# A change to a kernel

A Trainium2 kernel in raw Bass. Each change is traced through the code before it is run; then its result is given, and at the end why.

## The inputs

From the reference program:

~~~python
D_MODEL = 1024
BATCH = 1
SEQ = 512
DEPTH = 1
CHUNK = 64
N_MEM = 256
EPS = 1e-6
ROPE_THETA = 10000.0
NEG = -1e30
A_HEADS = 4
A_DK = 64
A_DV = 2 * A_DK
A_QK_W = A_HEADS * 2 * A_DK
A_WIDTH = A_HEADS * A_DV
Q_BLOCK = 128
B_HEADS = 8
B_DH = 64
B_WIDTH = B_HEADS * B_DH
B_LEFT_CHUNKS = 8
B_MAX_REL = 256
X_HEADS = 4
X_DH = D_MODEL // X_HEADS
D_FF = -(-(8 * D_MODEL) // (3 * 256)) * 256
OFF_QA = 0
OFF_KA = OFF_QA + A_QK_W
OFF_VA = OFF_KA + A_QK_W
OFF_QB = OFF_VA + A_WIDTH
OFF_KB = OFF_QB + B_WIDTH
OFF_VB = OFF_KB + B_WIDTH
OFF_GA = OFF_VB + B_WIDTH
OFF_GB = OFF_GA + D_MODEL
IN_COLS = OFF_GB + D_MODEL
GRID_W = 64
CTX_LEN = 256
D_HYENA = 512
D_GLA = D_MODEL - D_HYENA
GLA_HEADS = 4
GLA_DK = D_GLA // 2
GLA_DV = D_GLA
GLA_HEAD_DK = GLA_DK // GLA_HEADS
GLA_HEAD_DV = GLA_DV // GLA_HEADS
GATE_RANK = 16
GATE_NORMALIZER = 16.0
GLA_CHUNK = 64
SHORT_CONV = 3
FILTER_EMB = 33
FILTER_BANDS = (FILTER_EMB - 1) // 2
FILTER_HIDDEN = 64
FAST_DECAY_PCT = 0.3
def setup_inputs(seed=0):
    out = dict(first_inputs(seed))
    for name, value in second_inputs(seed + 1).items():
        if name != "x":
            out[name + "_2"] = value
    return out
def setup_inputs(seed=0):
    import zlib
    import numpy as np
    out = dict(_drawn_inputs(seed))
    spreads = {}
    factors = {'lam_k1': 3.595,
     'lam_q2': 3.807,
     'rel_bias': 8.0,
     'norm_cross_g': 8.0,
     'norm_mem_g': 6.595,
     'ctx_2': 3.68,
     'c_ctx_2': 4.791,
     'conv_b_2': 3.777,
     'gk_b_fwd_2': 8.0,
     'gk_w_bwd_2': 3.787,
     'gk_b_bwd_2': 8.0,
     'gla_norm_2': 8.0,
     'norm_ffn_g': 5.65,
     'norm_mlp_2': 3.799}
    for name, (base, spread) in spreads.items():
        noise = np.random.default_rng([zlib.crc32(name.encode()), seed]).standard_normal(out[name].shape)
        drawn = base * np.exp(spread * noise) if base else spread * noise
        out[name] = __import__('jax').numpy.asarray(drawn.astype(out[name].dtype))
    for name, factor in factors.items():
        out[name] = (out[name] * factor).astype(out[name].dtype)
    return out
~~~

## The kernel

This version passes the check below. Parts that the changes do not touch are left out, as marked.

~~~python
import collections
from contextlib import ExitStack
import concourse.bass as bass
import numpy as np
from concourse import mybir
ALU = mybir.AluOpType
ACT = mybir.ActivationFunctionType
AX = mybir.AxisListType
F32 = mybir.dt.float32
F32R = mybir.dt.float32r
P = 128
D = 1024
DT = D // P
S = 512
# ... lines 15 to 22 left out
X_HEADS = 4
D_FF = 2816
FT = D_FF // P
# ... lines 26 to 36 left out
EMB, HID = 33, 64
# ... lines 38 to 45 left out
PAIRS = 2
UNFOLD = (("hyp", 6, 0, 2, 8, 0), ("hyp", 10, 1, 3, 2, 1), ("hyp", 7, 6, 4, 3, 4), ("hyp", 11, 7, 5, 6, 5))
# ... lines 48 to 55 stand in the diff
            ("subln_g", 1), ("gla_norm_2", 1), ("hyena_bias_2", 4), ("gk_b_fwd_2", 2),
            ("gk_b_bwd_2", 2), ("c_2", 8), ("c_ctx_2", 8), ("b_ada_2", 48), ("conv_w_2", 36),
# ... lines 58 to 74 left out
class Own:
    def __init__(self, eng, sem):
        self.eng, self.sem, self.n = eng, sem, 0
# ... lines 78 to 80 left out
    def settle(self):
        self.eng.wait_ge(self.sem, self.n)
    def step(self, ins):
        self.mark(ins)
        self.settle()
def build(nc, t, out):
    ctx = ExitStack()
    with ctx:
# ... lines 89 to 96 left out
        def sem(name):
            return ctx.enter_context(nc.semaphore(name))
# ... lines 99 to 108 left out
        acc = place("acc", [P, S])
        tmp = [place(f"tmp{i}", [P, S]) for i in range(4)]
        ident = place("ident", [P, P])
        ones = place("ones", [P, P])
        vec = place("vec", [P, VECS])
        cS = place("cS", [P, DT, 2])
        mod = place("mod", [P, 48, 2])
# ... lines 116 to 122 left out
        ada_part = place("ada_part", [P, S])
        Z = (top[0] + 511) // 512 * 512
        def z(name, kb, shape, dt=F32):
            return place(name, shape, dt, at=Z + int(kb * 1024))
        def hz(name, kb, shape, dt=F32):
            return place(name, shape, dt, at=h_at + int(kb * 1024))
# ... lines 129 to 135 left out
        tok = z("tok", 48, [P, ST, D])
        rope = z("rope", 64, [P, 2, S])
        vecload = z("vecload", 68, [P, 2, P])
        gain_rows = z("gain_rows", 71, [DT, P])
# ... lines 140 to 150 stand in the diff
        attB = [z(f"attB{i}", kb, [P, ST, S]) for i, kb in enumerate((8, 32))]
        pB = [z(f"pB{i}", 96 + 2 * i, [P, S]) for i in range(4)]
# ... lines 153 to 158 left out
        memtok = hz("memtok", 0, [P, 2, D])
        mem_t = [hz(f"mem_t{i}", 8 + i, [P, MEM]) for i in range(2)]
        mem_sq = hz("mem_sq", 10, [P, D])
# ... lines 162 to 173 left out
        ctxtok = z("ctxtok", 88, [P, 2, D])
# ... lines 175 to 231 left out
        yH = hz("yH", 0, [P, DT, S], F32R)
        yL = hz("yL", 16, [P, DT, S], F32R)
        mH = [z(f"mH{i}", 32 * i, [P, DT, S], F32R) for i in range(2)]
        mL = [z(f"mL{i}", 32 * i + 16, [P, DT, S], F32R) for i in range(2)]
        final = z("final", 64, [P, ST, D])
# ... lines 237 to 244 stand in the diff
            v = w.rearrange("(k p) n -> p k n", p=P)[:, k0:k0 + kt, :]
            return lambda i: v[:, :, (i + c0) * P:(i + c0 + 1) * P]
# ... lines 247 to 254 left out
        w_ada = t["w_ada_2"][0].rearrange("(k p) n -> p k n", p=P)
        w_ckv = t["w_ckv"][0]
        gu = t["w_gate_up"][0].rearrange("(k p) n -> p k n", p=P)
# ... lines 258 to 299 left out
        for s_ in stages:
# ... lines 301 to 308 left out
        outs, in_bank, made = 0, {}, collections.Counter()
        parts = [Stage("sa", HT, 2, None), Stage("sb", HT, 2, None, (1, 2, 0))]
        for un in U_:
# ... lines 312 to 325 left out
        def first_u(name):
            return at[name, 0].u
# ... lines 328 to 334 left out
        slab_in = [sem(f"slab_in{i}") for i in range(SLOTS)]
# ... lines 336 to 346 left out
        vec_t, x_t, x_sq, x_c, x_acc, stat_sum, stat_v, stat_r = (
            sem(n) for n in ("vec_t", "x_t", "x_sq", "x_c", "x_acc", "stat_sum",
                             "stat_v", "stat_r"))
        row_kept = sem("row_kept")
        small_ok, rel_moved, r_ok = (sem(n) for n in ("small_ok", "rel_moved", "r_ok"))
        SILU_OK, LAM_EXP = 2, 3
# ... lines 353 to 361 stand in the diff
            ("scored", "maxed", "exped", "normed", "turned", "kept", "pv_done"))
# ... lines 363 to 371 stand in the diff
        mix_high, mem_high, sum_ok, mg_high, o_high, prod_ok, f_high, m_high = (
            sem(n) for n in ("mix_high", "mem_high", "sum_ok", "mg_high", "o_high", "prod_ok", "f_high", "m_high"))
# ... lines 374 to 394 left out
        A_ITEMS, B_ITEMS, C_ITEMS = A_HEADS * ST, B_HEADS * ST, X_HEADS * ST
# ... lines 396 to 398 left out
        def item(g):
            if g < A_ITEMS:
                return "a", g, g // ST, g % ST
            n = g - A_ITEMS
# ... lines 403 to 412 stand in the diff
            k = with_half.index(g)
            return fill_units[k // 2], k % 2
        QUERY_PIECES = (4, 3, 4, 3, 4, 3, 3, 4, 4, 4, 4)
        def cross_some(s_):
            if s_ >= len(QUERY_PIECES):
                return []
            lo = sum(QUERY_PIECES[:s_])
            found = collections.OrderedDict()
            for n in range(lo, lo + QUERY_PIECES[s_]):
# ... lines 422 to 425 left out
        FILL = [(at[name, i], p) for name, i in WEAVE for p in ((0, 1) if name == "hyp" else (None,))]
# ... lines 427 to 429 left out
        PAIR_STEP = [1 + FILL.index((at["uu", HT + k], None)) for k in range(HT)]
        def ended_at(s_):
            un, part = FILL[s_ - 1] if 0 < s_ <= len(FILL) else (None, 0)
            return un if part != 0 else None
        def scaled(n0, k, n):
            return bank((7, 2, 0)[(k - 2) % 3], n) if n0 == 0 and k >= 2 else tmp[k % 3][:, 0:n]
# ... lines 436 to 445 stand in the diff
        @block.sync
# ... lines 447 to 456 stand in the diff
                        sp.wait_ge(low_done, un.u - (SLOTS - 1))
# ... lines 458 to 465 stand in the diff
                if e < SLOTS:
                    load(e, e + 1)
            sp.dma_start(rope[:], t["k_rope"].rearrange("a p s -> p a s")).then_inc(tables_in, 16)
            for k, name in enumerate(("lam_q1", "lam_k1", "lam_q2", "lam_k2")):
                sp.dma_start(lam_parts[:, k, :], t[name][0].partition_broadcast(P)).then_inc(tables_in, 16)
            sp.dma_start(rel_ext[:, 0:REL], t["rel_bias"][0]).then_inc(tables_in, 16)
            load(SLOTS, SLOTS + 2)
            for name, n in VEC_ROWS:
# ... lines 474 to 477 left out
                    src = src.rearrange("a b -> (a b)") if len(src.shape) == 2 else src.rearrange("a b c -> (a b c)")
# ... lines 479 to 488 stand in the diff
                for d, name in enumerate(("gk_w_fwd_2", "gk_w_bwd_2")):
                    at_row = 2 * RANK * f + d * RANK
                    sp.dma_start(gate_raw[at_row:at_row + RANK, d, :], t[name][0]).then_inc(gate_in, 16)
            load(at["ogp", 2].u, first_u("kp"))
            sp.wait_ge(md_ok, 2 * DT)
            sp.dma_start(masks[:], t["k_tri"]).then_inc(gla_in, 16)
            sp.dma_start(reset[:], t["k_reset"]).then_inc(gla_in, 16)
            load(first_u("kp"), len(U_))
            for tt in range(ST):
                if tt % 2:
                    sp.wait_ge(fin_act, tt // 2 + 1)
                else:
                    sp.wait_ge(fin_dve, tt // 2 + 1)
                sp.dma_start(out[0][tt * P:(tt + 1) * P, :], final[:, tt, :]).then_inc(fin_out, 16)
            sp.wait_ge(fin_out, 64)
        @block.gpsimd
        def _(pool):
            pool.memset(ones[:], 1.0).then_inc(const_in, 1)
            for un in U_:
# ... lines 508 to 512 left out
                else:
# ... lines 514 to 519 stand in the diff
                    if un is at[name, i]:
# ... lines 521 to 533 left out
        def _(act):
            own = Own(act, own_a)
            def high(u):
# ... lines 537 to 540 left out
                if u >= SLOTS:
                    act.wait_ge(unit_done, u - SLOTS + 1)
                s_, n = un.stage, width(un.stage)
                if s_.name == "grp":
                    act.activation(quarters(WH[un.slot])[:, :, 0:3, :], three(raw[un.slot]), ACT.Copy).then_inc(high_done, 1)
                    return
                act.activation(WH[un.slot][:, 0:s_.kt, 0:n], raw[un.slot][:, 0:s_.kt, 0:n],
                               ACT.Copy).then_inc(high_done, 1)
# ... lines 549 to 553 left out
            def prep_tile(n0, k, dst):
                act.wait_ge(x_t, n0 + k + 1)
                act.activation(dst, bank(3 + k % 2, MEM), ACT.Copy).then_inc(x_c, 1)
# ... lines 557 to 562 left out
            def side_keep(name, dst):
                act.wait_ge(stat_sum, stat_no[name] + 1)
                act.activation(dst[:], bank(6, MEM), ACT.Copy).then_inc(stat_r, 1)
# ... lines 566 to 602 left out
            act.activation(r[:], bank(7), ACT.Copy).then_inc(r_ok, 1)
# ... lines 604 to 625 left out
            act.activation(cS[:, :, 0], vec[:, VEC_AT["c_2"]:VEC_AT["c_2"] + DT], ACT.Silu).then_inc(small_ok, 1)
            act.activation(cS[:, :, 1], vec[:, VEC_AT["c_ctx_2"]:VEC_AT["c_ctx_2"] + DT], ACT.Silu).then_inc(small_ok, 1)
# ... lines 628 to 631 left out
            def exp_ab(g):
                kind, n, h, qt = item(g)
# ... lines 634 to 646 left out
            def keep_ab(m):
                kind, n, h, qt = item(m)
                act.wait_ge(turned["ab"], m + 1)
                if kind == "a" and h >= 2:
                    act.wait_ge(pv_done["ab"], h - 1)
                if kind == "b" and n >= 1:
                    act.wait_ge(pv_done["ab"], A_HEADS + n // 8)
                dst = (attA if kind == "a" else attB)[h % 2]
                act.activation(dst[:, 0:qt + 1, qt * P:(qt + 1) * P],
                               bank(7, (qt + 1) * P).rearrange("p (t c) -> p t c", c=P),
                               ACT.Copy).then_inc(kept["ab"], 1)
            for g in range(STEPS):
                if g < AB:
                    exp_ab(g)
                un, part = half_at(g)
# ... lines 662 to 669 left out
                if g == AB + 1:
                    act.wait_ge(maxed["ab"], AB)
                    for k in range(4):
                        act.wait_ge(head_n, k + 1)
                        act.activation(yaH[:, k, :], qA[:, k, :], ACT.Copy).then_inc(y_high, 1)
                if g == AB + 2:
                    for k in range(3):
                        act.wait_ge(out_b, k + 1)
                        act.activation(ybH[:, k, :], qB[:, k, :], ACT.Copy).then_inc(y_high, 1)
            act.wait_ge(out_b, 4)
            act.activation(ybH[:, 3, :], qB[:, 3, :], ACT.Copy).then_inc(y_high, 1)
# ... lines 681 to 686 left out
            for i in range(2 * DT):
                j = i // 2 + i % 2 * DT
                act.wait_ge(bank_free, at["gate", j].out + 1)
# ... lines 690 to 696 stand in the diff
                    if k:
                        memory_high(k - 1)
                    act.wait_ge(sum_ok, k + 1)
                    act.activation(mgH[:, k, :], tmp[1 + 2 * (k % 2)][:], ACT.Copy).then_inc(mg_high, 1)
            memory_high(DT - 1)
            root_table()
            side_root("mem", 8)
            def crossed(un):
                if un.i == 0:
                    side_keep("mem", rm)
# ... lines 707 to 720 left out
            def keep_c(m):
                h, qt = m // ST, m % ST
                act.wait_ge(turned["c"], m + 1)
                if h >= 2:
                    act.wait_ge(pv_done["c"], h - 1)
                act.activation(pcT[h % 2][:, :, qt * P:(qt + 1) * P],
                               bank(7, MEM).rearrange("p (t c) -> p t c", c=P), ACT.Copy).then_inc(kept["c"], 1)
            def high_c(h):
                act.wait_ge(pv_done["c"], h + 1)
# ... lines 730 to 732 left out
            for i in range(3):
                high(at["cq", i].u + SLOTS)
            for s_ in range(C_ITEMS + 2):
                if s_ < C_ITEMS:
                    exp_c(s_)
                for un in cross_ended(s_):
                    high(un.u + SLOTS)
# ... lines 740 to 743 left out
            high_c(X_HEADS - 1)
# ... lines 745 to 771 stand in the diff
                if i % 2 == 0:
                    act.wait_ge(bank_free, un.out + 1)
                    act.activation(tmp[i // 2 % 3][:], tmp[i // 2 % 3][:], ACT.Silu).then_inc(silu_done, 1)
# ... lines 775 to 790 stand in the diff
                    act.dma_start(fw[:, 2, :], t["filt_w3_2"][0]).then_inc(filt_in, 16)
                    for k, name in enumerate(("filt_b1_2", "filt_b2_2", "filt_b3_2", "filt_freq_2")):
                        for e in range(2):
                            act.dma_start(fvec[HID * e:HID * e + HID, k:k + 1], t[name].rearrange("a p -> p a")).then_inc(filt_in, 16)
            for i in range(8):
                high(at["dn0", i].u + SLOTS)
                if i == 3:
                    act.dma_start(decay[:], t["k_decay"].rearrange("(t p) c -> p t c", p=P)).then_inc(filt_in, 16)
# ... lines 799 to 801 left out
                if i == 2:
# ... lines 803 to 815 stand in the diff
                    act.wait_ge(ab_done, tt + 1)
                    for j in range(2):
                        ins = act.activation(abH[:, j, tt, :], ab[j][:], ACT.Copy)
# ... lines 819 to 824 left out
            def modulate(n0, shift, dh, tiles=range(DT)):
                for k in tiles:
                    act.wait_ge(md_t, DT + n0 // 2 + k + 1)
                    act.activation(dh[:, k, :], scaled(n0, k, S), ACT.Identity, bias=shift(k)).then_inc(md_h, 1)
            def context_high(tiles):
                for k in tiles:
                    act.activation(cH[:, k, :], ctxT[:, k, :], ACT.Identity, bias=mod[:, k, 1:2]).then_inc(md_h, 1)
            def keep_spec(un, dst):
                if un.i < HT - 1:
                    act.wait_ge(spec_done, (HT - 1) * "ab".index(un.stage.name[1]) + un.i + 1)
                else:
                    high(un.u + SLOTS)
                act.activation(dst, bank(un.bank), ACT.Copy).then_inc(bank_free, 1)
# ... lines 838 to 852 left out
            def soft(g):
# ... lines 854 to 857 left out
                act.activation(a[:], a[:], ACT.Ln, bias=ones[:, 0:1]).then_inc(g_ln, 1)
# ... lines 859 to 874 left out
            def keep_kend(g):
                act.wait_ge(kend_mm, g + 1)
                act.activation(kendT[g][:], bank(7).rearrange("p (t c) -> p t c", c=P), ACT.Copy)
                act.activation(kendcT[g][:], bank(2, MEM).rearrange("p (t c) -> p t c", c=P), ACT.Copy).then_inc(kend_kept, 1)
# ... lines 879 to 894 left out
            def high_Y(k):
                for c, (banks, places) in enumerate(zip(folded(k), ((k, 4 + k), (2 + k, 6 + k)))):
                    act.wait_ge(y_t, PAIRS * k + c + 1)
                    for b, q in zip(banks, places):
                        act.activation(YH[:, q, :], bank(b), ACT.Copy).then_inc(y_h, 1)
            for name, i in (("ogp", 0), ("ogp", 1), ("grp", 0), ("ogp", 2), ("ogp", 3)):
                high(at[name, i].u + SLOTS)
                if (name, i) == ("ogp", 1):
                    act.wait_ge(gate_in, 128)
                    act.activation(gate_w[:], gate_raw[:], ACT.Copy).then_inc(gate_h, 1)
# ... lines 905 to 919 left out
            for s_ in range(len(FILL) + 1):
# ... lines 921 to 929 left out
                if s_ == 8:
                    act.wait_ge(bank_free, at["ogp", 3].out + 1)
                    for k in range(HT):
                        act.activation(og[:, k, :], og[:, k, :], ACT.Silu).then_inc(own_a, 1)
# ... lines 934 to 936 left out
                for tt in range(HT):
                    if TURN_STEP[tt] == s_:
                        act.wait_ge(wt_mm, tt + 1)
                        act.activation(wtH[:, tt, :], bank(5 + tt % 2), ACT.Copy).then_inc(wt_h, 1)
                if un is at["hyp", 3]:
                    high_Y(0)
                if un is at["uu", 1]:
                    act.wait_ge(gh_y, G_HEADS)
                    for k in range(HT):
                        act.activation(yH[:, HT + k, :], og[:, k, :], ACT.Copy).then_inc(og_h, 1)
# ... lines 947 to 950 left out
            for c in range(HT):
                act.wait_ge(yc_ok, c + 1)
                act.activation(yH[:, c, :], tmp[2 + c % 2][:], ACT.Copy).then_inc(yc_h, 1)
# ... lines 954 to 989 left out
        def _(pe):
# ... lines 991 to 1045 left out
            def opening(name, rh, rl, order, ready, group, high_first=None):
                first = [at[name, j] for j in range(group)]
# ... lines 1048 to 1066 left out
            def tiles(n0=0, n=DT):
# ... lines 1068 to 1139 left out
            pe.transpose(ps[:, 4, P:P + n], vecload[0:n, 1, :], ident[0:n, 0:n]).then_inc(vec_t, 1)
# ... lines 1141 to 1179 left out
            def score_ab(g):
                kind, n, h, qt = item(g)
                nk = (qt + 1) * P
                if kind == "a":
                    for i in range(2):
# ... lines 1185 to 1189 left out
                        for o in range(2):
                            half_q = slice(at_q + 64 * o, at_q + 64 * o + 64)
                            for c in range(2):
                                rows = slice(64 * c, 64 * c + 64)
# ... lines 1194 to 1197 left out
                else:
# ... lines 1199 to 1202 left out
                    for o in range(2):
                        half_q = slice(qt * P + 64 * o, qt * P + 64 * o + 64)
                        for e in range(2):
                            rows = slice(64 * e, 64 * e + 64)
# ... lines 1207 to 1211 left out
            def turn_ab(m):
                kind, n, h, qt = item(m)
# ... lines 1214 to 1220 left out
            def weigh_a(h):
# ... lines 1222 to 1227 left out
                ins.then_inc(pv_done["ab"], 1)
            def weigh_b(p):
# ... lines 1230 to 1239 left out
                ins.then_inc(pv_done["ab"], 1)
# ... lines 1241 to 1243 left out
            for g in range(STEPS):
# ... lines 1245 to 1248 left out
                if g in HEAD_STEPS:
# ... lines 1250 to 1253 left out
                    pe.matmul(bank(6), ones[:], tmp[h][:], start=True, stop=True).then_inc(head_mm, 1)
                un, part = half_at(g)
# ... lines 1256 to 1264 left out
            for i in range(2 * DT):
                yh, yl = (ybH, ybL) if i % 2 else (yaH, yaL)
                if i == 0:
                    opening("up", yh, yl, tiles(0, 4), y_ok, 1)
                    continue
                if i == 1:
# ... lines 1271 to 1277 stand in the diff
            pe.wait_ge(tok_rr, 1)
            spread(6, 8, 2).then_inc(stat_sum, 1)
# ... lines 1280 to 1283 left out
            for lo in (0, 4):
                values("mv", tokens("mv", (memH, memL), 2, lo), lo)
# ... lines 1286 to 1302 left out
            def weigh_c(h):
# ... lines 1304 to 1310 left out
                ins.then_inc(pv_done["c"], 1)
# ... lines 1312 to 1343 left out
                    weigh_c(m // ST - 1)
            for un in (co0, co1, co2):
# ... lines 1346 to 1352 stand in the diff
                    piece(un, oH, oL, (6, 7), 6, DT)
                else:
# ... lines 1355 to 1377 stand in the diff
                    pe.wait_ge(filt_in, 16 * 12)
                else:
                    pe.wait_ge(f_sin, i)
                for e in range(2):
                    w, src = (fw[:, i, :], fh[(i - 1) % 2][0:HID, :]) if i else (fw[0:EMB, 0, :], zT[:])
                    ins = pe.matmul(ps[HID * e:HID * e + HID, 6, :], w, src, start=True, stop=True, skip_group_check=True)
                ins.then_inc(f_mm, 1)
            def filter_out(tt):
                if tt == 0:
                    pe.wait_ge(filt_in, 16 * 15)
# ... lines 1388 to 1390 left out
                for o in range(2):
                    for j in range(2):
                        rows = slice(HID * j, HID * j + HID)
                        ins = pe.matmul(ps[64 * o:64 * o + 64, (3, 6)[tt % 2] + j, :],
                                        fh[0][rows, tt * P + 64 * o:tt * P + 64 * o + 64], fout[rows, :],
                                        start=True, stop=True, skip_group_check=True)
                ins.then_inc(f_out, 1)
            pe.wait_ge(small_ok, SILU_OK)
            for i in range(2 * FT):
                if i == 0:
                    opening("gu", hH, hL, tiles(), res["co"], 1)
                    stat("co")
                else:
                    unit(at["gu", i], hH, hL)
# ... lines 1405 to 1413 stand in the diff
                if i in (1, 3, 5):
                    filter_mm(i // 2)
            filter_out(0)
            for i in range(8):
# ... lines 1418 to 1430 stand in the diff
                if i == 1:
                    pe.wait_ge(mod_ok, 1)
                    pe.wait_ge(nsum_ok, HT)
                    for c in range(HT):
                        ins = pe.matmul(ps[:, 5, c:c + 1], nsum[:, c * P:(c + 1) * P], ones[:, 0:1], start=True,
                                        stop=True, skip_group_check=True)
# ... lines 1437 to 1439 left out
            token_sums(acc, 0)
# ... lines 1441 to 1544 left out
            def scores_gla(j):
# ... lines 1546 to 1549 left out
                for d in range(2):
                    g = 2 * d + j
                    for b in range(ST):
                        for n in range(2):
                            c = slice(b * P + n * CHUNK, b * P + (n + 1) * CHUNK)
                            at_c = d * 256 + b * CHUNK
                            for e in range(2):
                                rows = slice(64 * e, 64 * e + 64)
# ... lines 1558 to 1562 left out
            def weigh_gla(j):
# ... lines 1564 to 1572 left out
                for b in range(ST):
                    c = slice(b * P, (b + 1) * P)
                    for d in range(2):
                        g = 2 * d + j
                        for n in (2 * b, 2 * b + 1):
                            tok_rows = slice(64 * (n % 2), 64 * (n % 2) + 64)
                            for e in range(2):
                                rows = slice(64 * e, 64 * e + 64)
# ... lines 1581 to 1719 left out
        def _(dve):
# ... lines 1721 to 1804 left out
            def evict_ab(g):
                un, part = half_at(g)
# ... lines 1807 to 1815 left out
            def max_ab(g):
                kind, n, h, qt = item(g)
# ... lines 1818 to 1832 left out
            def norm_ab(g):
                kind, n, h, qt = item(g)
# ... lines 1835 to 1845 left out
            def keep_out(head):
# ... lines 1847 to 1851 left out
                elif head % 2:
                    dve.wait_ge(pv_done["ab"], A_HEADS + (head - A_HEADS) // 2 + 1)
                    dve.tensor_copy(qB[:, (head - A_HEADS) // 2, :], bank(2)).then_inc(out_b, 1)
            def y_low(k):
                src, yh, yl = (qA, yaH, yaL) if k < 4 else (qB, ybH, ybL)
                dve.wait_ge(y_high, k + 1)
                dve.tensor_tensor(yl[:, k % 4, :], src[:, k % 4, :], yh[:, k % 4, :].bitcast(F32),
                                  ALU.subtract).then_inc(y_ok, 1)
# ... lines 1860 to 1893 left out
            dve.wait_ge(y_ok, DT)
# ... lines 1895 to 1920 left out
            def residual(name, scale=None, g=None, squares=True, done=None, second=None, after=None, ahead=None, hi=None):
                if squares:
                    own.step(dve.memset(acc[:], 0.0))
                def one(un):
# ... lines 1925 to 1952 left out
                    dve.tensor_tensor(acc[:], acc[:], tmp[un.i % 2][:], ALU.add).then_inc(res[done], 1)
# ... lines 1954 to 1958 left out
            dve.wait_ge(stat_r, stat_no["mem"] + 1)
# ... lines 1960 to 1977 left out
            def out_c(h):
                dve.wait_ge(pv_done["c"], h + 1)
# ... lines 1980 to 1994 left out
            out_c(X_HEADS - 1)
            residual("co", g="norm_ffn_g", done="co")
# ... lines 1997 to 2036 stand in the diff
                i = un_i // 2
# ... lines 2038 to 2046 left out
            def filter_rows(un_i):
                tt = un_i // 2
                if un_i % 2 == 0:
                    dve.wait_ge(filt_in, 16 * 15)
# ... lines 2051 to 2069 left out
            residual("dn0", squares=False, after=filter_layer)
            own.step(dve.memset(nsum[:], 0.0))
# ... lines 2072 to 2082 stand in the diff
                                                  vec[:, VEC_AT[name]:VEC_AT[name] + DT], ALU.add, ALU.mult))
            own.settle()
# ... lines 2085 to 2156 left out
            dve.wait_ge(gla_in, 32)
# ... lines 2158 to 2164 left out
            def sums(g):
# ... lines 2166 to 2218 left out
            def conv(un):
# ... lines 2220 to 2223 left out
                dve.wait_ge(conv_t, 1 + (HYP_FIRST + HYP_LAST).index(tile))
# ... lines 2225 to 2242 left out
            def masked(j):
# ... lines 2244 to 2251 left out
                for h in range(2):
                    for e in range(2):
                        rows = slice(64 * e, 64 * e + 64)
# ... lines 2255 to 2475 left out
def kernel(**inputs):
# ... lines 2477 to 2489 left out
    for i, (shape, dtype) in enumerate(_OUTS):
        dt = _mybir.dt.from_np(_np.dtype(dtype))
        outs.append(nc.dram_tensor(f"out_{i}_dram", shape, dt, kind="ExternalOutput").ap())
# ... lines 2493 to 2496 left out
~~~

## The check

Each version is built for the chip and then run in the instruction-level simulator with its race detector on. The run must end, and the outputs must be finite and agree with the reference within bounds. A version can fail by a data race, a semaphore race, a deadlock, NaN or inf, wrong values, a read of memory that it has not written, or a refusal by the build. The simulator fills memory that was never written with NaN and refuses most reads of bytes that still belong to an earlier tile.

## Change 1, to the kernel above

~~~diff
--- before.py
+++ after.py
@@ -48,8 +48,11 @@
 COS_AT, SIN_AT = (0, 1, 8, 2), (4, 5, 3, 6)
 STATE_ORDER = (0, 2, 1, 3)
 SLOTS = 3
-ADA = (("v", 4), ("v", 5), ("p", 0), ("v", 6), ("v", 7), ("p", 1), ("v", 8), ("v", 9), ("p", 2), ("v", 10), ("v", 11), ("p", 3))
-ADA_USES = (("p", 2, 8), ("p", 5, 14), ("s", 0, 17), ("p", 8, 20), ("p", 11, 26), ("s", 1, 29))
+ADA_SETS = 4
+ADA_OPS, ADA_HALVES = 32 * ADA_SETS, 6 * ADA_SETS
+ADA_LAST = (3, 7, 11, 15, 23, 31)
+ADA_TAKEN = (1, 2, 3, 4, 6, 8)
+ADA_SUMS_AT = (10, 17, 24, 32)
 SLAB_KT = 8
 VEC_ROWS = [("norm_mix_g", 8), ("norm_cross_g", 8), ("norm_mem_g", 8), ("norm_ffn_g", 8),
             ("norm_final_g", 8), ("norm_mix_2", 8), ("norm_mlp_2", 8), ("norm_final_2", 8),
@@ -140,11 +143,9 @@
         lam_parts = z("lam_parts", 70, [P, 4, A_DK])
         bias_t = z("bias_t", 80, [P, B_HEADS, S])
         rows = z("rows", 89, [P, S])
-        mod_rows = hz("mod_rows", 0, [8, 8, P])
-        mod_rows2 = hz("mod_rows2", 4, [32, P])
-        ada_sum = ([z(f"ada_sum{i}", 66 + 2 * i, [P, S]) for i in range(3)] + [ada_part]
-                   + [z("ada_sum4", 91, [P, S]), z("ada_sum5", 93, [P, S]), acc, ada_part])
-        ada_w = [z(f"ada_w{i}", kb, [P, DT, S]) for i, kb in enumerate((28, 72))]
+        mod_rows = hz("mod_rows", 0, [16 * ADA_SETS, P])
+        ada_sum = [z(f"ada_sum{i}", kb, [P, S]) for i, kb in enumerate((91, 93, 104))] + [acc, ada_part, tmp[3]]
+        ada_w = [z(f"ada_w{i}", kb, [P, DT // 2, S]) for i, kb in enumerate((72, 80, 28, 36))]
         rel_ext = z("rel_ext", 16, [B_HEADS, 768])
         attA = [z(f"attA{i}", 48 + 8 * i, [P, ST, S]) for i in range(2)]
         pA = [z(f"pA{i}", 64 + 4 * i, [P, 2, S]) for i in range(4)]
@@ -237,8 +238,7 @@
         ps = ctx.enter_context(nc.psum_tensor("ps", [P, 8, S], F32))
         def bank(i, n=S, m=P):
             return ps[0:m, i, 0:n]
-        mod_dram = nc.dram_tensor("mod_rows_dram", (P, D), F32, kind="Internal")
-        mod2_dram = nc.dram_tensor("mod_sums_dram", (8, S), F32, kind="Internal")
+        mod_dram = nc.dram_tensor("mod_sums_dram", (4 * ADA_SETS, S), F32, kind="Internal")
         x_dram = nc.dram_tensor("x_kept_dram", (P, DT, S), F32, kind="Internal")
         bias_dram = nc.dram_tensor("bias_ext", (B_HEADS, 768), F32, kind="Internal")
         def columns(w, k0=0, kt=DT, c0=0):
@@ -353,9 +353,8 @@
         spec_done = sem("spec_done")
         rot_done, rope_r, v_done, sig_done = (
             sem(n) for n in ("rot_done", "rope_r", "v_done", "sig_done"))
-        ada_done, mod_in, mod_mm = (
-            sem(n) for n in ("ada_done", "mod_in", "mod_mm"))
-        ada_in = [sem(f"ada_in{i}") for i in range(2)]
+        ada_done, mod_mm = sem("ada_done"), sem("mod_mm")
+        ada_in = [sem(f"ada_in{i}") for i in range(4)]
         row_out, ada_v = sem("row_out"), sem("ada_v")
         scored, maxed, exped, normed, turned, kept, pv_done = (
             {k: sem(f"{n}_{k}") for k in ("ab", "c")} for n in
@@ -363,9 +362,10 @@
         pv_out = sem("pv_out")
         out_a, out_b = sem("out_a"), sem("out_b")
         head_sq, head_mm, head_v, head_r = (sem(n) for n in ("head_sq", "head_mm", "head_v", "head_r"))
-        y_ok, silu_done, mem_in, own_v, own_a, mod_ok = (
-            sem(n) for n in ("y_ok", "silu_done", "mem_in", "own_v", "own_a", "mod_ok"))
-        ctx_in, gla_in, filt_in = (sem(n) for n in ("ctx_in", "gla_in", "filt_in"))
+        y_ok, silu_done, side_in, own_v, own_a, mod_ok = (
+            sem(n) for n in ("y_ok", "silu_done", "side_in", "own_v", "own_a", "mod_ok"))
+        gla_in, filt_in = sem("gla_in"), sem("filt_in")
+        MEM_IN, CTX_IN = 16, 32
         gate_in, gate_h, gate_ok = (sem("gate_" + n) for n in ("in", "high", "ok"))
         og_h, yc_ok, yc_h = (sem(n) for n in ("og_h", "yc_ok", "yc_h"))
         h_ok, y_high, head_n = sem("h_ok"), sem("y_high"), sem("head_n")
@@ -403,10 +403,13 @@
             return "b", n, n // 8 * 2 + n % 2, n % 8 // 2
         fill_units = [at["qkb", i] for i in range(8)] + [at["gate", i] for i in range(16)]
         with_half = [g for g in range(STEPS) if g not in HEAD_STEPS]
-        def ada_taken(n):
-            if ADA[n][0] == "v":
-                return ada_v, sum(kind == "v" for kind, _ in ADA[:n + 1])
-            return ada_done, [use[:2] for use in ADA_USES].index(("p", n)) + 1
+        def ada_block(h):
+            return (4 + 2 * (h // 6), 5 + 2 * (h // 6), h // 6)[h % 6 // 2]
+        def ada_taken(h):
+            return 8 * (h // 6) + ADA_TAKEN[h % 6]
+        def ada_fetches(i):
+            before, now = (min(ADA_OPS, 9 * (j // 2) - (1 if j % 2 else 6)) for j in (i - 1, i))
+            return [h for h in range(4, ADA_HALVES) if before <= 32 * ((h - 4) // 6) + ADA_LAST[(h - 4) % 6] < now]
         def half_at(g):
             if g not in with_half:
                 return None, 0
@@ -436,10 +439,10 @@
         def folded(k):
             return ((at["uu", HT + k].bank, at["uu", HT + k + 2].bank), (at["uu", k].bank, at["uu", k + 2].bank))
         block = ctx.enter_context(nc.Block())
-        def fetch_ada(eng, n, tiles):
-            at_col = ADA[n][1] * S
-            for k in tiles:
-                eng.dma_start(ada_w[n % 2][:, k:k + 2, :], w_ada[:, k:k + 2, at_col:at_col + S]).then_inc(ada_in[n % 2], 16)
+        def fetch_ada(eng, h):
+            at_col, k0 = ada_block(h) * S, h % 2 * (DT // 2)
+            for k in (0, 2):
+                eng.dma_start(ada_w[h % 4][:, k:k + 2, :], w_ada[:, k0 + k:k0 + k + 2, at_col:at_col + S]).then_inc(ada_in[h % 4], 16)
         CONSTS_IN = 2
         last_un, LAST_BANK = at["m2_3", DT - 1], (at["m2_3", DT - 1].bank, 6)
         token_half = (slice(0, MEM), slice(MEM, S))
@@ -447,10 +450,12 @@
         def _(sp):
             sp.dma_start(ident[:], t["k_square"][0]).then_inc(tok_in, 16)
             sp.dma_start(gain_rows[:], t["norm_mix_g"].rearrange("a (n p) -> (a n) p", p=P)).then_inc(tok_in, 16)
-            def load_ada(n, part):
-                if (n, part) == (0, 0):
+            def load_ada(h):
+                if h == 0:
+                    sp.wait_ge(pv_done["c"], X_HEADS)
+                if h == 2:
                     sp.wait_ge(unit_done, first_u("gu"))
-                fetch_ada(sp, n, (4 * part, 4 * part + 2))
+                fetch_ada(sp, h)
             def load(lo, hi):
                 for un in U_[lo:hi]:
                     if un.u >= SLOTS:
@@ -458,8 +463,8 @@
                     s_ = un.stage
                     dst = wide(raw[un.slot]) if s_.wide else raw[un.slot][:, 0:s_.kt, 0:width(s_)]
                     sp.dma_start(dst, s_.source(un.i)).then_inc(slab_in[un.slot], 16)
-                    if s_.name == "gu" and 0 <= un.i - SLOTS < 4:
-                        load_ada((un.i - SLOTS) // 2, (un.i - SLOTS) % 2)
+                    if s_.name == "gu" and un.i in (0, 1, 3, 4):
+                        load_ada((0, 1, 3, 4).index(un.i))
             for e in range(DT // 2):
                 some = slice(2 * e * P, (2 * e + 2) * P)
                 sp.dma_start(tok[:, :, some], t["x"][0].rearrange("(t p) d -> p t d", p=P)[:, :, some]).then_inc(tok_q[e], 16)
@@ -479,10 +484,10 @@
                 sp.dma_start(vecload[c:c + n, side, :], src.rearrange("(n p) -> n p", p=P)).then_inc(vec_in, 16)
             load(SLOTS + 2, at["up", 3].u)
             sp.wait_ge(unit_done, first_u("up"))
-            sp.dma_start(memtok[:], t["mem"][0].rearrange("(t p) d -> p t d", p=P)).then_inc(mem_in, 16)
+            sp.dma_start(memtok[:], t["mem"][0].rearrange("(t p) d -> p t d", p=P)).then_inc(side_in, 16)
             load(at["up", 3].u, at["cq", 3].u)
             sp.wait_ge(bank_free, first_out("cq"))
-            sp.dma_start(ctxtok[:], t["ctx_2"][0].rearrange("(t p) d -> p t d", p=P)).then_inc(ctx_in, 16)
+            sp.dma_start(ctxtok[:], t["ctx_2"][0].rearrange("(t p) d -> p t d", p=P)).then_inc(side_in, 16)
             load(at["cq", 3].u, at["ogp", 2].u)
             sp.wait_ge(const_in, CONSTS_IN)
             for f in range(4):
@@ -514,6 +519,10 @@
                     pool.tensor_tensor(WL[un.slot][:, 0:s_.kt, 0:n], raw[un.slot][:, 0:s_.kt, 0:n],
                                        WH[un.slot][:, 0:s_.kt, 0:n].bitcast(F32),
                                        ALU.subtract).then_inc(low_done, 1)
+                if s_.name in ("gu", "dn0") and 3 <= un.u - first_u("gu") <= 2 * FT + 1 and (un.u - first_u("gu")) % 2:
+                    p = (un.u - first_u("gu") - 3) // 2
+                    pool.wait_ge(silu_done, 2 * p + 1)
+                    pool.tensor_tensor(tmp[p % 3][:], tmp[p % 3][:], r[:], ALU.mult).then_inc(silu_done, 1)
                 if un is at["qp", 0]:
                     pool.memset(gate_raw[:], 0.0).then_inc(const_in, 1)
                 for n, (name, i, one, two, less, both) in enumerate(UNFOLD):
@@ -690,7 +699,7 @@
                 act.activation(gates[:, j, :], gates[:, j, :], ACT.Sigmoid).then_inc(sig_done, 1)
                 high(at["up", i].u + SLOTS)
                 if i in (4, 6):
-                    act.wait_ge(mem_in, 16)
+                    act.wait_ge(side_in, MEM_IN)
                     side_square(memtok[:, i // 2 - 2, :], mem_sq, 6 + i // 2, 7 + i // 2)
                 if i % 2:
                     k = i // 2
@@ -745,27 +754,19 @@
             def context(un):
                 squared(un, g="norm_ffn_g")
                 if un.i in (3, 5):
-                    act.wait_ge(ctx_in, 16)
+                    act.wait_ge(side_in, CTX_IN)
                     side_square(ctxtok[:, un.i // 2 - 1, :], ctx_sq, 9 + un.i // 2, 10 + un.i // 2)
                 prep_tile(16, un.i, ctxT[:, un.i, :])
             follow("co", context)
             stat("ffn", r)
             side_root("ctx", 10)
             def keep_rows(m):
-                kind, n, _ = ADA_USES[m]
                 if m:
                     act.wait_ge(row_out, 16 * m)
                 act.wait_ge(ada_done, m + 1)
-                if kind == "p":
-                    block = ADA[n][1]
-                    act.activation(rows[:, 0:256], bank(5, 256), ACT.Copy).then_inc(row_kept, 1)
-                    act.wait_ge(row_kept, m + 1)
-                    act.dma_start(mod_dram[:, block * 256:(block + 1) * 256], rows[:, 0:256]).then_inc(row_out, 16)
-                else:
-                    act.activation(rows[:], bank(5), ACT.Copy).then_inc(row_kept, 1)
-                    act.wait_ge(row_kept, m + 1)
-                    act.dma_start(mod2_dram[4 * n:4 * n + 4, :],
-                                  rows[0:97:32, :]).then_inc(row_out, 16)
+                act.activation(rows[:], bank(5), ACT.Copy).then_inc(row_kept, 1)
+                act.wait_ge(row_kept, m + 1)
+                act.dma_start(mod_dram[4 * m:4 * m + 4, :], rows[0:97:32, :]).then_inc(row_out, 16)
             for i in range(2 * FT):
                 un = at["gu", i]
                 high(un.u + SLOTS)
@@ -775,16 +776,14 @@
                 else:
                     act.wait_ge(prod_ok, i // 2 + 1)
                     act.activation(fH[:, i // 2, :], bank(un.bank), ACT.Copy).then_inc(f_high, 1)
-                    n = i // 2
-                    if 2 <= n < len(ADA):
-                        act.wait_ge(*ada_taken(n - 2))
-                        fetch_ada(act, n, range(0, DT, 2))
+                for h in ada_fetches(i):
+                    act.wait_ge(ada_v, ada_taken(h - 4))
+                    fetch_ada(act, h)
                 if i == 3:
                     side_keep("ctx", rc)
-                for m, use in enumerate(ADA_USES):
-                    if use[2] == i - 1:
-                        keep_rows(m)
-                if i == 30:
+                if i - 1 in ADA_SUMS_AT:
+                    keep_rows(ADA_SUMS_AT.index(i - 1))
+                if i == 34:
                     act.dma_start(zT[:], t["k_z"]).then_inc(filt_in, 16)
                     act.dma_start(fw[0:EMB, 0, :], t["filt_w1_2"][0]).then_inc(filt_in, 16)
                     act.dma_start(fw[:, 1, :], t["filt_w2_2"][0]).then_inc(filt_in, 16)
@@ -803,13 +802,8 @@
                     for e in range(2):
                         act.dma_start(fout[HID * e:HID * e + HID, :], t["filt_wout_2"][0][:, e * D_HY:(e + 1) * D_HY]).then_inc(filt_in, 16)
                 if i == 4:
-                    act.wait_ge(row_out, 16 * len(ADA_USES))
-                    act.dma_start(mod_rows2[:], mod2_dram[:, :].rearrange("b (m p) -> (b m) p", p=P)).then_inc(mod_in, 16)
-                    for q in range(2):
-                        for e in range(2):
-                            first = 32 * (2 * q + e)
-                            act.dma_start(mod_rows[:, 4 * e + 2 * q:4 * e + 2 * q + 2, :],
-                                          mod_dram[first:first + 2, :].rearrange("c (m p) -> m c p", p=P)).then_inc(mod_in, 16)
+                    act.wait_ge(row_out, 16 * ADA_SETS)
+                    act.dma_start(mod_rows[:], mod_dram[:, :].rearrange("b (m p) -> (b m) p", p=P)).then_inc(row_out, 16)
             def high_ab(un):
                 if un.i % 2:
                     tt = un.i // 2
@@ -1271,7 +1265,7 @@
                     pe.wait_ge(y_ok, DT)
                 unit(at["up", i], yh, yl)
                 if i == 1:
-                    pe.wait_ge(mem_in, 16)
+                    pe.wait_ge(side_in, MEM_IN)
                 if i % 2:
                     prep_tile(memtok, 2, 8, i // 2)
             opening("out", mgH, mgL, tiles(), res["up"], 1)
@@ -1346,7 +1340,7 @@
                 pe.wait_ge(pv_out, 6)
                 piece(un, oH, oL, (4, 5), 4, DT)
             pe.wait_ge(pv_out, 2 * X_HEADS)
-            pe.wait_ge(ctx_in, 16)
+            pe.wait_ge(side_in, CTX_IN)
             for i in range(DT):
                 un = at["co", i]
                 if i < 3:
@@ -1355,23 +1349,12 @@
                     unit(un, oH, oL)
                 prep_tile(ctxtok, 2, 16, i)
             def ada(m):
-                kind, b, _ = ADA_USES[m]
                 if m:
                     pe.wait_ge(row_kept, m)
-                if kind == "s":
-                    pe.wait_ge(ada_v, 4 * (b + 1))
-                    for j in range(4):
-                        ins = pe.matmul(ps[32 * j:32 * j + 1, 5, :], ones[:, 0:1], ada_sum[4 * b + j][:],
-                                        start=True, stop=True, skip_group_check=True)
-                    ins.then_inc(ada_done, 1)
-                    return
-                pe.wait_ge(ada_in[b % 2], 64 * (b // 2 + 1))
-                for k in range(0, DT, 2):
-                    for q in range(2):
-                        for e in range(2):
-                            j = 32 * (2 * q + e)
-                            ins = pe.matmul(ps[j:j + 2, 5, 0:256], cS[:, k + q, :], ada_w[b % 2][:, k + q, e * 256:(e + 1) * 256],
-                                            start=(k == 0), stop=(k == DT - 2), skip_group_check=True)
+                pe.wait_ge(ada_v, 8 * (m + 1))
+                for j in range(4):
+                    ins = pe.matmul(ps[32 * j:32 * j + 1, 5, :], ones[:, 0:1], ada_sum[(4 * m + j) % 6][:],
+                                    start=True, stop=True, skip_group_check=True)
                 ins.then_inc(ada_done, 1)
             def filter_mm(i):
                 if i == 0:
@@ -1405,9 +1388,8 @@
                 if i == 2:
                     pe.wait_ge(tok_rr, 2)
                     spread(6, 10, 2).then_inc(stat_sum, 1)
-                for m, use in enumerate(ADA_USES):
-                    if use[2] == i:
-                        ada(m)
+                if i in ADA_SUMS_AT:
+                    ada(ADA_SUMS_AT.index(i))
             pe.wait_ge(bank_free, at["gu", 29].out + 1)
             for i in range(8):
                 unit(at["dn0", i], fH[:, 0:8], fL[:, 0:8])
@@ -1418,13 +1400,8 @@
                 unit(at["dn1", i], fH[:, 8:15], fL[:, 8:15])
                 if i in (1, 3, 5):
                     filter_out(i // 2 + 1)
-            pe.wait_ge(mod_in, 80)
-            for c in range(2):
-                for e in range(2):
-                    for q in range(2):
-                        pe.matmul(ps[:, 5, c * 16 + e * 8:c * 16 + e * 8 + 8], mod_rows[:, 4 * e + 2 * q + c, :], ident[0:8, 0:8],
-                                  start=(q == 0), stop=(q == 1), skip_group_check=True)
-            pe.transpose(ps[:, 5, 32:64], mod_rows2[:], ident[0:32, 0:32]).then_inc(mod_mm, 1)
+            pe.wait_ge(row_out, 16 * (ADA_SETS + 1))
+            pe.transpose(ps[:, 5, 0:64], mod_rows[:], ident[0:64, 0:64]).then_inc(mod_mm, 1)
             pe.wait_ge(bank_free, at["gu", 43].out + 1)
             for i in range(8):
                 unit(at["dn2", i], fH[:, 15:22], fL[:, 15:22])
@@ -1997,40 +1974,43 @@
             stat("ffn")
             side_stat(10, 12)
             dve.wait_ge(stat_r, stat_no["ffn"] + 1)
-            def ada_steps(n, lo, hi):
-                if not 0 <= n < len(ADA) or ADA[n][0] != "v":
-                    return
-                if lo == 0:
-                    dve.wait_ge(ada_in[n % 2], 64 * (n // 2 + 1))
-                made = ada_taken(n)[1]
-                if made == 8 and hi == DT:
-                    dve.wait_ge(ada_done, 3)
-                for k in range(lo, hi):
-                    w, c = ada_w[n % 2][:, k, :], cS[:, k, 0:1]
-                    if k == 0:
-                        own.step(dve.tensor_scalar(bank(6), w, c, None, ALU.mult))
-                    elif k < DT - 1:
-                        own.step(dve.scalar_tensor_tensor(bank(6), w, c, bank(6), ALU.mult, ALU.add))
-                    else:
-                        dve.scalar_tensor_tensor(ada_sum[made - 1][:], w, c, bank(6), ALU.mult, ALU.add).then_inc(ada_v, 1)
+            def ada_op(o):
+                s_, j = divmod(o, 32)
+                n, k, c = (j // 8, j % 8, 0) if j < 16 else (2, (j - 16) // 2, j % 2)
+                h, m = 6 * s_ + 2 * n + k // 4, 4 * s_ + n + c
+                if k % 4 == 0 and c == 0:
+                    dve.wait_ge(ada_in[h % 4], 32 * (h // 4 + 1))
+                w, by, sums = ada_w[h % 4][:, k % 4, :], cS[:, k, c:c + 1], bank(4 if c else 6)
+                if k == 0:
+                    own.step(dve.tensor_scalar(sums, w, by, None, ALU.mult))
+                elif k == 3:
+                    dve.scalar_tensor_tensor(sums, w, by, sums, ALU.mult, ALU.add).then_inc(ada_v, 1)
+                    dve.wait_ge(ada_v, 8 * s_ + (2 * n if n < 2 else 4 + c) + 1)
+                elif k < DT - 1:
+                    own.step(dve.scalar_tensor_tensor(sums, w, by, sums, ALU.mult, ALU.add))
+                else:
+                    if m >= 6:
+                        dve.wait_ge(ada_done, (m - 6) // 4 + 1)
+                    dve.scalar_tensor_tensor(ada_sum[m % 6][:], w, by, sums, ALU.mult, ALU.add).then_inc(ada_v, 1)
+            def ada_ops(lo, hi):
+                for o in range(max(lo, 0), min(hi, ADA_OPS)):
+                    ada_op(o)
             dve.wait_ge(small_ok, SILU_OK)
             for p in range(FT):
                 gate_un, up_un = at["gu", 2 * p], at["gu", 2 * p + 1]
                 dve.wait_ge(unit_done, gate_un.u + 1)
                 dve.tensor_tensor(tmp[p % 3][:], bank(gate_un.bank), r[:], ALU.mult).then_inc(bank_free, 1)
-                ada_steps(p - 2, 3, DT)
+                ada_ops(9 * p - 6, 9 * p - 1)
                 dve.wait_ge(unit_done, up_un.u + 1)
-                own.step(dve.tensor_tensor(bank(up_un.bank), bank(up_un.bank), r[:], ALU.mult))
-                dve.wait_ge(silu_done, p + 1)
+                dve.wait_ge(silu_done, 2 * p + 2)
                 dve.tensor_tensor(bank(up_un.bank), bank(up_un.bank), tmp[p % 3][:], ALU.mult).then_inc(prod_ok, 1)
-                if p == 11:
-                    dve.wait_ge(ada_done, 3)
+                ada_ops(9 * p - 1, 9 * p)
                 dve.wait_ge(f_high, p + 1)
                 rest(bank(up_un.bank), fH[:, p, :], fL[:, p, :]).then_inc(bank_free, 1)
                 taken(up_un)
                 if p == 1:
                     dve.wait_ge(stat_r, stat_no["ctx"] + 1)
-                ada_steps(p - 1, 0, 3)
+                ada_ops(9 * p, 9 * p + 3)
             def filter_layer(un_i):
                 if un_i not in (1, 3, 5):
                     return
@@ -2072,11 +2052,12 @@
             residual("dn1", squares=False, after=filter_rows)
             dve.wait_ge(mod_mm, 1)
             b_ada = vec[:, VEC_AT["b_ada_2"]:VEC_AT["b_ada_2"] + 48]
+            made = ps[:, 5, 0:16 * ADA_SETS].rearrange("p (s j) -> p s j", j=16)
             for c in range(2):
-                dve.tensor_tensor(mod[:, 0:16, c].rearrange("p (b e m) -> p e b m", e=2, m=2),
-                                  ps[:, 5, c * 16:(c + 1) * 16].rearrange("p (e b m) -> p e b m", e=2, m=2),
-                                  b_ada[:, 0:16].rearrange("p (b e m) -> p e b m", e=2, m=2), ALU.add)
-            dve.tensor_tensor(mod[:, 16:48, 0], ps[:, 5, 32:64], b_ada[:, 16:48], ALU.add).then_inc(mod_ok, 1)
+                dve.tensor_tensor(mod[:, 0:16, c].rearrange("p (s j) -> p s j", j=4), made[:, :, 8 + 4 * c:12 + 4 * c],
+                                  b_ada[:, 0:16].rearrange("p (s j) -> p s j", j=4), ALU.add)
+            dve.tensor_tensor(mod[:, 16:48, 0].rearrange("p (s j) -> p s j", j=8), made[:, :, 0:8],
+                              b_ada[:, 16:48].rearrange("p (s j) -> p s j", j=8), ALU.add).then_inc(mod_ok, 1)
             dve.wait_ge(mod_ok, 1)
             for c, (name, m, col) in enumerate((("norm_mix_2", 8, 0), ("norm_mix_2", 8, 1), ("norm_mlp_2", 32, 0))):
                 own.mark(dve.scalar_tensor_tensor(gain[:, c, :], mod[:, m:m + DT, col], 1.0,
~~~

### Trace

1. Inventory of the diff, in its order.
   - Constants: the `ADA`/`ADA_USES` tables give way to `ADA_SETS = 4`, `ADA_OPS` = 128, `ADA_HALVES` = 24 and the step tables.
   - Buffers: `mod_rows` becomes [64, 128]. `ada_sum` becomes six entries at Z+91, 93 and 104, then `acc`, `ada_part`, `tmp[3]`. `ada_w` becomes four 8 KiB halves at 72, 80, 28 and 36. One DRAM scratch of (16, 512) replaces two.
   - Semaphores: `ada_in` grows to four, `side_in` replaces `mem_in` and `ctx_in`, and `mod_in` goes.
   - SP: h = 0 waits for `pv_done["c"]`, h = 2 for `unit_done`, and loads attach to gu 0, 1, 3 and 4.
   - GpSimd: `tmp[p % 3]` is multiplied by `r`, incrementing `silu_done`.
   - ScalarE: `keep_rows`, the fetches, and the filter loads moved to i = 34.
   - TensorE: `ada` sums only, and a single 64-row transpose.
   - VectorE: `ada_op` works in banks 6 and 4, with new places in the `FT` loop; the `mod` unpacking changes.

2. Shapes. Set m writes `mod_dram[4 * m:4 * m + 4, :]`, so four sets fill 16 rows. With p = 128 columns each, `(b m)` gives 64 rows, matching `mod_rows`. Its transpose has 64 columns in bank 5. Per set, j = 0..7 are the two v blocks, 8..11 p with c = 0, and 12..15 p with c = 1. `made[:, :, 8 + 4 * c:12 + 4 * c]` and `made[:, :, 0:8]` match. The v blocks are 4 to 11, which are tiles 16 to 47. This layout is right.

3. `silu_done` now has two sources. Can the ScalarE increment of pair p+1 stand in for the GpSimd increment of pair p? ScalarE at i = 2p+2 first passed `act.wait_ge(prod_ok, p + 1)` at i = 2p+1. VectorE issues that product only after `dve.wait_ge(silu_done, 2 * p + 2)`. The values therefore arrive as 1 (ScalarE), 2 (GpSimd), 3, 4, and so on. The last, p = 21, runs at offset 45, which is 2·FT+1, and reaches 44. No ambiguity arises.

4. Can GpSimd stall the slab chain? For p = 0 it finishes the low part at offset 3 and waits for `silu_done` 1. ScalarE at i = 0 calls `high(un.u + SLOTS)`, offset 3, and then the Silu. Neither waits on a later low part. For p = 10, offset 23 is raised at i = 20, just before its Silu. The chain advances. Operands `tmp` and `r` are SBUF, which GpSimd may read.
   The product is up · (silu · r), the same algebra as before. `r` reaches GpSimd ordered through `stat_r`, `bank_free` and `silu_done`.

5. `ada_w` reuse. `fetch_ada` adds 32 per half, and VectorE waits for 32·(h//4 + 1). A refill of h waits for `ada_taken(h - 4)`. For h = 4 that is `ADA_TAKEN[0]` = 1, the increment at k = 3 of h = 0. For h = 5 it is 2, the end of block 0. Each set makes 8 increments: k = 3 gives one for each v block and two for p, and k = 7 gives the same. The waits for `ada_v` after k = 3 are 1, 3, 5 and 6 for set 0. The p order at k = 3 is c = 0 (5), c = 1 (6), which agrees.

6. `ada_sum` reuse. m = 6 waits for `ada_done` ≥ 1, which covers sums 0 to 3, and 6 % 6 = 0 belongs to them. m = 10 waits for 2, and slot 4 held sum 4 of set 1, covered. m = 9 waits for `(9-6)//4 + 1` = 1, and slot 3 was in set 0. These close.
   What occupied Z+72..88 and Z+104 before is in lines left out, so nothing is concluded there. Z+91 overlaps `ctxtok`, but its first write is op 7 at p = 1, long after the co preparations.

7. PSUM bank 6 in the opening trips. `ada_ops` at p = 0: `(9 * p - 6, 9 * p - 1)` is (-6, -1), empty; `(-1, 0)` is empty; `ada_ops(9 * p, 9 * p + 3)` is ops 0, 1, 2. Each has c = 0, so `sums` is `bank(6)`. At p = 1 the first call runs ops 3 to 7, still on bank 6.

8. Who else holds bank 6 then? TensorE at i == 2 runs `pe.wait_ge(tok_rr, 2)` and `spread(6, 10, 2).then_inc(stat_sum, 1)`. ScalarE at i == 3 runs `side_keep("ctx", rc)`, which waits for `stat_sum` and copies `bank(6, MEM)`. The body of `spread` is left out, but its result is read from bank 6 by that printed line.

9. Was there a line separating them? In the version before, `ada_steps(p - 1, 0, 3)` returned at p = 0 since n = -1. The first vector op came at p = 1, after `dve.wait_ge(stat_r, stat_no["ctx"] + 1)`. In the new version the `if p == 1` wait is unchanged, but ops 0 to 2 come a whole trip before it and ops 3 to 7 come earlier in its own trip.

10. Could another chain order them? Ops 0 to 2 follow `unit_done` for gu 1 and `f_high` 1. TensorE reaches the spread after gu 2, whose slab is prepared without anything from those ops. At p = 1 VectorE waits only for `unit_done` of gu 2, and the spread is issued after that unit. Nothing printed makes ops 3 to 7 wait for `stat_sum`.
    On the other side, ScalarE at i = 3 first passes `prod_ok` 2, and VectorE gives that after ops 3 to 7. So the copy into `rc` always comes after eight accumulation ops have used bank 6. Either the spread overwrote the partial sum, or the sum overwrote the statistic.

11. The Trainium skill's PSUM page says that two engines on one bank and quadrant at once raise a collision, and that the chip does not arbitrate. TensorE's write and VectorE's read and write of all 128 partitions fit that case.

12. Remaining places. `side_in` rises to 16 with the memory load and to 32 with the context load. The second is issued after `bank_free` reaches the first cq output, later than the uses at up, so the merged count is sound. `row_out` reaches 80 once the read-back lands, after its wait for 64. Whether bank 4 is free of gu outputs depends on lines left out.

13. Ranking. The bank 6 overlap is met first, in the first two pairs of gu. It is present on every schedule, as no wait separates the context statistic from ops 0 to 7. Wrong `rc` or modulation values would follow, but the race detector should report the unordered accesses first. The forecast is a data race.

Verdict before the run: it fails with a data race (chance of passing: 7 in 100).

### Result

The version failed with a data race.

~~~text
PsumBankConflict: PSUM bank conflict (core 0): DVE WRITE(ps) and the earlier PE WRITE(ps) both use PSUM bank 6, partitions 0-31, and nothing orders them: the earlier instruction is PE instruction #2547 and engine DVE is only synchronized with PE instructions through #2521.
Prior Instruction I-6596 :  PE Matmult out=[dt.float32@ps_set+3200:[[4096, 128], [1, 128]]] in=[dt.float32@ident_67_set:[[128, 128], [1, 128]], dt.float32@tok_r_76_set+11:[[12, 128], [0, 128]]] start_tensor_calc=True stop_tensor_calc=True is_transpose=True tile_size=(128, 128) tile_position=(0, 0)  update:S[stat_sum]++1
Current Instruction I-13089 : DVE TensorScalarPtr wait:S[ada_in0]>=32 out=[dt.float32@ps_set+3072:[[4096, 128], [1, 512]]] in=[dt.float32@ada_w0_98_set:[[2048, 128], [1, 512]], dt.float32@cS_70_set:[[16, 128], [1, 1]]] op0=AluOpType.mult reverse0=False op1=AluOpType.bypass reverse1=False apply_transpose=False is_tensor_scalar_addr=False is_scalar_tensor_tensor=False is_tensor_tensor_scan=False negate_second_output=False  update:S[own_v]++1
~~~

## Trying a fix

Step 10 found it: PE #2547 is `spread(6, 10, 2)`, and the DVE write on `ada_in0` is op 0. Moving only the `stat_r` wait to p = 0 would deadlock against `prod_ok` 2, so `side_keep` must move to i = 1 too.

~~~diff
--- before.py
+++ after.py
@@ -780,5 +780,5 @@
                     act.wait_ge(ada_v, ada_taken(h - 4))
                     fetch_ada(act, h)
-                if i == 3:
+                if i == 1:
                     side_keep("ctx", rc)
                 if i - 1 in ADA_SUMS_AT:
@@ -2009,5 +2009,5 @@
                 rest(bank(up_un.bank), fH[:, p, :], fL[:, p, :]).then_inc(bank_free, 1)
                 taken(up_un)
-                if p == 1:
+                if p == 0:
                     dve.wait_ge(stat_r, stat_no["ctx"] + 1)
                 ada_ops(9 * p, 9 * p + 3)
~~~

Op 0 now follows `stat_r`, which follows the copy of bank 6 and, through `stat_sum`, the spread. ScalarE at i = 1 needs only `prod_ok` 1 and gu 2, whose high part was raised before the loop, so no cycle is seen. Left-out lines could still hold a dependence of gu 2 on pair 1, an earlier tenant of `rc`, or a gu output in bank 4. These leave moderate risk. Chance of passing: 77 in 100.

The patched version failed with a data race.

~~~text
RaceCondition: Single-core race (core 0)
WRITE(ps) without proper synchronization with prior op READ(ps) which is DVE instruction #590, but this WRITE is only synchronized with DVE instructions through #589.
Prior Instruction I-13107 : DVE TensorScalarPtr wait:S[own_v]>=211 out=[dt.float32@ada_sum0_95_set:[[512, 128], [1, 512]]] in=[dt.float32@ada_w1_99_set+1536:[[2048, 128], [1, 512]], dt.float32@cS_70_set+14:[[16, 128], [1, 1]], dt.float32@ps_set+3072:[[4096, 128], [1, 512]]] op0=AluOpType.mult reverse0=False op1=AluOpType.add reverse1=False apply_transpose=False is_tensor_scalar_addr=False is_scalar_tensor_tensor=True is_tensor_tensor_scan=False negate_second_output=False  update:S[ada_v]++1
[cut]
~~~

### A second try, on top of the first

The bank 6 conflict at op 0 is gone, and a second fault that it hid shows. The prior instruction is op 7: `ada_w1` +1536 is h = 1, k = 7, and `cS` +14 is the same k. It reads `bank(6)` into `ada_sum0`, steps `ada_v`, and nothing waits for it. The writer's line is cut; it is most likely op 8, the `tensor_scalar` that restarts `bank(6)`, since #589 would be op 6, the last that `own_v` covers. Change 1 dropped the `own.step` of the product with `r`, which used to stand between two such blocks. The same gap opens before ops 16, 32 and most later blocks. A repair can wait for the increments made before a block: 8 a set and 2 a v block, so `8 * s_ + 2 * n`.

~~~diff
--- before.py
+++ after.py
@@ -1983,4 +1983,5 @@
                 w, by, sums = ada_w[h % 4][:, k % 4, :], cS[:, k, c:c + 1], bank(4 if c else 6)
                 if k == 0:
+                    dve.wait_ge(ada_v, 8 * s_ + 2 * n)
                     own.step(dve.tensor_scalar(sums, w, by, None, ALU.mult))
                 elif k == 3:
~~~

For n = 0, 1, 2 the waits are 0, 2 and 4 in set 0, each equal to the increments already issued by VectorE itself, so no deadlock can come of them. At c = 1 the same count has been reached, and `bank(4)` is covered by the `own.step` calls between. A fault in bank 4 or in the reused `Z` space, resting on left-out lines, could still show after op 8. Chance of passing: 77 in 100.

The patched version passed the check.

The pass confirms both waits in the simulator; it was not run on a chip. The patch cures both faults that the check reported, but no run shows that a chip would spoil a value without the second wait. It gives up the overlap of ops 0 to 2 with gu 2. At c = 1 the new wait adds nothing. The `k == 0` wait was not run alone. "needs only `prod_ok` 1 and gu 2" is false: the spread also waits for `tok_rr` 2. That gu 2 was raised "before the loop" rests on left-out lines. "nothing waits for it" is too strong: op 11's wait for `ada_v` 3 covers op 7, but it comes only after op 8. That the writer, whose line is cut, is op 8 is an inference; the pass bears it out, since the second try added only the wait before a block's first write.

## Why change 1 failed

The first rule comes from the message and the PSUM page: two engines' accesses to one bank and quadrant need a wait between them, and the chip supplies none. Before the change, `ada_steps` returned at p = 0 and in its first call at p = 1, so the `stat_r` wait at p = 1 came ahead of every write of a sum.

A chip could be harmed: a spread that lands before op 6 has written the bank loses the statistic, and one that lands between two of ops 0 to 7 spoils the sum, even without a same-cycle collision. A spread that lands after op 7 has read the bank spoils neither, but op 8 can still overwrite the statistic before the copy.

The second rule comes from the second run: the check does not take VectorE's issue order as ordering a write after an earlier read of the same bytes; a semaphore wait or an explicit drain must cover the read. The product's `own.step` used to give it.

The trace in hindsight. The forecast was right. Steps 7 to 10 decided it. Step 10's "At p = 1 VectorE waits only for `unit_done` of gu 2" is false: ops 3 to 7 also wait for `ada_in[1]` and `ada_v`; neither orders the spread. Step 10's "Either the spread overwrote the partial sum, or the sum overwrote the statistic" is too strong, and so is step 13's "would follow": op 7 only reads bank 6, so a spread that lands after that read harms neither unless op 8 precedes the copy. Steps 9 and 13 leave out op 8, which `ada_ops(9 * p - 1, 9 * p)` runs at p = 1, also ahead of the `stat_r` wait, so nine ops are exposed: ops 0 to 7 to the spread, and op 8, which follows the spread through `unit_done` of gu 3, to the copy; the eight before `prod_ok` 2 are counted correctly. The inventory in step 1 passes over the dropped `own.step` of the product, so no step meets the second fault. Step 12 left bank 4 open because lines are left out; the patched version uses it from op 17 and passed, which settles it for the simulator only. Step 8 took the target of `spread` from the line that reads it, and the message confirms bank 6. Step 6's claim that what occupied Z+72..88 before is in lines left out is false in part: `pA`, `bias_t` and the old `ada_w[1]` stand there in printed lines.

To carry over. When accumulation is moved to earlier loop trips, list every other user of its PSUM bank in those trips and check that the old wait, or another, still orders each of them against the moved accesses. When a settled instruction is dropped, look for the later accesses that its wait also ordered.
